# A change to a kernel

A Trainium2 kernel in raw Bass. Each change is traced through the code before it is run; then its result is given, and at the end why.

## The inputs

From the reference program:

~~~python
D_MODEL = 1024
BATCH = 1
SEQ = 512
DEPTH = 2
N_MIXERS = 2
EPS = 1e-6
M_HEADS = 8
M_QK_DIM = D_MODEL // (2 * M_HEADS)
M_V_DIM = D_MODEL // M_HEADS
M_CHUNK = 64
GATE_CAP = 15.0
M_IN = 2 * M_HEADS * M_QK_DIM + M_HEADS * M_V_DIM + D_MODEL + 2 * M_HEADS
A_HEAD_DIM = 64
A_Q_HEADS = D_MODEL // A_HEAD_DIM
A_KV_HEADS = 2
A_GROUP = A_Q_HEADS // A_KV_HEADS
WINDOW = 128
A_BLOCK = 128
A_IN = (A_Q_HEADS + 2 * A_KV_HEADS) * A_HEAD_DIM
D_FF = int(math.ceil(8 * D_MODEL / 3 / 128)) * 128
CONV_W = 3
N_MLSTM_LAYERS = (DEPTH + 1) // 2
N_ATTN_LAYERS = DEPTH // 2
kernel_name = "hybrid_mlstm_swa_sink_convffn"
_drawn_inputs = setup_inputs
def setup_inputs(seed: int = 0) -> dict:
    key = jax.random.key(seed)
    ks = jax.random.split(key, 24)
    nrm = lambda k, shape, s: jax.random.normal(k, shape, jnp.float32) * s
    LM, LA = N_MLSTM_LAYERS, N_ATTN_LAYERS
    f_bias = jnp.broadcast_to(jnp.linspace(3.0, 6.0, M_HEADS), (LM, M_HEADS)) + nrm(ks[2], (LM, M_HEADS), 0.1)
    i_bias = nrm(ks[3], (LM, M_HEADS), 0.1)
    gain = lambda k: 1.0 + nrm(k, (DEPTH, D_MODEL), 0.02)
    return {
        "x": nrm(ks[0], (BATCH, SEQ, D_MODEL), 1.0),
        "m_w_in": nrm(ks[1], (LM, D_MODEL, M_IN), D_MODEL ** -0.5),
        "m_gate_bias": jnp.stack([i_bias, f_bias], axis=1),
        "m_head_norm": 1.0 + nrm(ks[4], (LM, M_HEADS * M_V_DIM), 0.02),
        "m_w_out": nrm(ks[5], (LM, M_HEADS * M_V_DIM, D_MODEL), (M_HEADS * M_V_DIM) ** -0.5),
        "a_w_in": nrm(ks[6], (LA, D_MODEL, A_IN), D_MODEL ** -0.5),
        "a_b_in": nrm(ks[7], (LA, A_IN), 0.02),
        "a_sinks": nrm(ks[8], (LA, A_Q_HEADS), 0.5),
        "a_w_out": nrm(ks[9], (LA, A_Q_HEADS * A_HEAD_DIM, D_MODEL), (A_Q_HEADS * A_HEAD_DIM) ** -0.5),
        "a_b_out": nrm(ks[10], (LA, D_MODEL), 0.02),
        "norm_mix_pre": gain(ks[11]),
        "norm_mix_post": gain(ks[12]),
        "norm_ffn_pre": gain(ks[13]),
        "norm_ffn_post": gain(ks[14]),
        "f_w_up": nrm(ks[15], (DEPTH, D_MODEL, 2 * D_FF), D_MODEL ** -0.5),
        "f_conv_w": nrm(ks[16], (DEPTH, CONV_W, D_FF), CONV_W ** -0.5),
        "f_conv_b": nrm(ks[17], (DEPTH, D_FF), 0.02),
        "f_w_down": nrm(ks[18], (DEPTH, D_FF, D_MODEL), D_FF ** -0.5),
    }
def setup_inputs(seed=0):
    import zlib
    import numpy as np
    out = dict(_drawn_inputs(seed))
    spreads = {}
    factors = {'m_head_norm': 2.68, 'a_sinks': 7.666, 'norm_ffn_post': 3.2, 'f_conv_b': 3.316}
    for name, (base, spread) in spreads.items():
        noise = np.random.default_rng([zlib.crc32(name.encode()), seed]).standard_normal(out[name].shape)
        drawn = base * np.exp(spread * noise) if base else spread * noise
        out[name] = __import__('jax').numpy.asarray(drawn.astype(out[name].dtype))
    for name, factor in factors.items():
        out[name] = (out[name] * factor).astype(out[name].dtype)
    return out
~~~

## The kernel

This version passes the check below. Parts that the changes do not touch are left out, as marked.

~~~python
from contextlib import ExitStack
import concourse.bass as bass
from concourse import mybir
F32 = mybir.dt.float32
F32R = mybir.dt.float32r
BF16 = mybir.dt.bfloat16
ALU = mybir.AluOpType
ACT = mybir.ActivationFunctionType
AX = mybir.AxisListType
P = 128
EPS = 1e-6
GATE_CAP = 15.0
# ... lines 13 to 15 left out
CREDIT = 4
def trunk(nc, x, m_w_in, m_gate_bias, m_head_norm, m_w_out, a_w_in, a_b_in, a_sinks, a_w_out,
          a_b_out, norm_mix_pre, norm_mix_post, norm_ffn_pre, norm_ffn_post, f_w_up, f_conv_w,
          f_conv_b, f_w_down, out):
    S, D = x.shape[1], x.shape[2]
    NB = S // P
    KT = D // P
    FF = f_w_down.shape[1]
    FT = FF // P
    MH = m_gate_bias.shape[2]
    DK, DV = D // (2 * MH), D // MH
    DH = 64
    QH = a_sinks.shape[1]
    KVH = (a_w_in.shape[2] // DH - QH) // 2
    HALF = 512
    ROWS = 2 * MH
    NS = 2 * NB
    HG = MH // 2
    AG = 4
    ASTEPS = QH // AG
    assert NB == 4 and KT == 8 and FT == 22 and MH == 8 and DV == P and DK == 64 and KVH == 2
    QK_UNITS, V_UNITS, O_UNITS = 2 * MH * DK // P, MH * DV * D // (P * D), D // P
# ... lines 38 to 40 left out
    G_V = G_QK + QK_UNITS
    G_O = G_V + V_UNITS
    G_MOUT = G_O + O_UNITS
    G_UP = [G_MOUT + KT, 0]
    G_DOWN = [G_UP[0] + 2 * FT, 0]
    G_AIN = G_DOWN[0] + FT
    A_UNITS = (QH + 2 * KVH) * DH // P
    A_TILE = [0, 1, 2, 3, KT, KT + 1, 4, 5, 6, 7]
    G_AOUT = G_AIN + A_UNITS
    G_UP[1] = G_AOUT + KT
    G_DOWN[1] = G_UP[1] + 2 * FT
    SLOT = [7] + [n % 4 for n in range(QK_UNITS + V_UNITS + O_UNITS)]
    FFN_SLOTS = [4 + n % 4 for n in range(2 * FT)] + [n % 2 for n in range(FT - TAIL)]
    FFN_SLOTS += list(range(4, 4 + TAIL))
    SLOT += [(k + 4) % 8 for k in range(KT)] + FFN_SLOTS
    SLOT += [n % 4 for n in range(A_UNITS)] + [4, 5, 6, 7, 2, 3, 0, 1] + FFN_SLOTS
    DMAS = [1] * len(SLOT)
    for q in [G_GATE] + [G_AIN + n for n in range(A_UNITS) if A_TILE[n] < KT]:
# ... lines 59 to 63 left out
    def counted(g):
        return g + 1 + CREDIT
    with ExitStack() as ctx:
        def sb(name, shape, dt=F32):
            return ctx.enter_context(nc.sbuf_tensor(name, shape, dt))
        def sem(name):
            return ctx.enter_context(nc.semaphore(name))
        ps = ctx.enter_context(nc.psum_tensor("ps", [P, 8, HALF], F32))
        raw = sb("raw", [P, 4, D])
        w_hi = sb("w_hi", [P, 8, D], F32R)
        w_lo = sb("w_lo", [P, 8, D], F32R)
        act_hi = sb("act_hi", [P, KT, S], F32R)
        act_lo = sb("act_lo", [P, KT, S], F32R)
# ... lines 77 to 83 stand in the diff
        ones = sb("ones", [P, 1])
        band = sb("band", [P, 2 * P])
        u_rows = sb("u_rows", [MH, S])
        junk = sb("junk", [P, HG, P], BF16)
        stat = sb("stat", [P, 2, 4])
        eps_col = sb("eps_col", [P, 1])
        VECS = 2 * 4 * FT + MH + A_UNITS
        vecs = sb("vecs", [P, VECS])
        taps = [vecs[:, l * 4 * FT:(l + 1) * 4 * FT].rearrange("p (j f) -> p j f", j=4) for l in range(2)]
        head_norm = vecs[:, 8 * FT:8 * FT + MH]
        a_bias = vecs[:, 8 * FT + MH:VECS]
        gate_b = sb("gate_b", [P, 2])
        hn_half = sb("hn_half", [P, MH])
        gt = sb("gt", [P, NB, 4, MH])
# ... lines 98 to 120 stand in the diff
        va = arena[:, 20 * KB:22 * KB].rearrange("p (c f) -> p c f", c=NB)
        sc = arena[:, 22 * KB:30 * KB].rearrange("p (b j k) -> p b j k", b=2, j=AG)
        p_t = arena[:, 30 * KB:38 * KB].rearrange("p (b j k) -> p b j k", b=2, j=AG)
        o_tok = arena[:, 38 * KB:46 * KB].rearrange("p (b f) -> p b f", b=2)
        b_out = arena[:, 60 * KB:64 * KB]
        hid = arena[:, 0:44 * KB].rearrange("p (f t) -> p f t", f=FT)
        cv = arena[:, 44 * KB:48 * KB].rearrange("p (b t) -> p b t", b=2)
        tmp = arena[:, 48 * KB:52 * KB]
        zn = arena[:, 52 * KB:60 * KB].rearrange("p (b f) -> p b f", b=2)
        hid_pair = [[w[:, 2, j * HALF:(j + 1) * HALF] for w in (w_hi, w_lo)] for j in range(2)]
        raw_in = [sem(f"raw_in{i}") for i in range(4)]
        w_hi_done, w_lo_done, w_used = sem("w_hi_done"), sem("w_lo_done"), sem("w_used")
        x_in = [sem(f"x_in{i}") for i in range(NB)]
        gain_in = sem("gain_in")
        vec_in, const_in, bout_in = sem("vec_in"), sem("const_in"), sem("bout_in")
# ... lines 136 to 141 left out
        zn_done, zt_done, z_hi, z_lo = sem("zn_done"), sem("zt_done"), sem("z_hi"), sem("z_lo")
# ... lines 143 to 148 left out
        v_mm, v_done = sem("v_mm"), sem("v_done")
        row_ready = sem("row_ready")
        row_act = sem("row_act")
        u_mm, e_raw, e_exp, st_mm, w_done, n_mm, num_done, c_done, sq_done = (
            sem(n) for n in ("u_mm", "e_raw", "e_exp", "st_mm", "w_done", "n_mm", "num_done",
                             "c_done", "sq_done"))
# ... lines 155 to 163 left out
        def values(half, b):
            return (w_used, counted(G_V + 4 * half + 3)) if b == NB - 1 else (v_mm, 3 * half + b + 1)
        def products(n):
            last = [G_MOUT + KT, G_DOWN[0] + FT, G_AOUT + KT, G_DOWN[1] + FT][n // NB] - 1
            return (w_used, counted(last)) if n % NB == NB - 1 else (y_done, n - n // NB + 1)
# ... lines 169 to 180 left out
                    ("out", NB - 1, 3), ("y", NB - 1), ("post", NB - 1), ("pre", NB - 1),
                    ("turn", "norm", NB - 1, 0), ("turn", "norm", NB - 1, 1)]
        AT_STEPS = NB * ASTEPS
        WORK = [[w for w in block_work(s) if w[2 if w[0] == "turn" else 1] >= 0]
                for s in range(AT_STEPS + 2)]
        TURNS = [w for ws in WORK for w in ws if w[0] == "turn"]
        def turn_of(what, b, half):
# ... lines 188 to 193 stand in the diff
        OUT_SPLITS = {0: [0, 1], 1: [2, 3], 2: [4], 3: [5, 6], 4: [7]}
        LAST = TURNS[-2:]
        def unit(slot):
            return (w_hi[:, slot].rearrange("p (k c) -> p k c", k=KT),
                    w_lo[:, slot].rearrange("p (k c) -> p k c", k=KT))
        block = ctx.enter_context(nc.Block())
        @block.sync
        def _(sp):
            def load(g, src, dst=None):
                s = SLOT[g] % 4
                dst = raw[:, s] if dst is None else dst
                nc.sync.dma_start(dst, src).then_inc(raw_in[s], 16)
            def load_free(g):
                last = [q for q in range(g) if SLOT[q] % 4 == SLOT[g] % 4]
                if last:
                    sp.wait_ge(w_lo_done, counted(last[-1]))
# ... lines 210 to 214 left out
            for b in range(NB):
# ... lines 216 to 218 left out
                if b == 1:
                    w_k = m_w_in[0].rearrange("(k p) n -> p k n", p=P)
                    wg = raw[:, 3].rearrange("p (k c) -> p k c", k=KT)
# ... lines 222 to 227 left out
            def load_qk(n):
                load_free(G_QK + n)
                load(G_QK + n, w_k[:, :, n * P:(n + 1) * P],
                     raw[:, SLOT[G_QK + n] % 4].rearrange("p (k c) -> p k c", k=KT))
# ... lines 232 to 273 left out
            def ffn_loads(l):
# ... lines 275 to 281 left out
                with sp.Fori(1, FT // 2) as i:
                    for j in range(4):
                        sp.wait_ge(w_lo_done, i * 4 + counted(up + j - 4))
# ... lines 285 to 290 left out
                with sp.Fori(1, (FT - TAIL) // 2) as i:
                    for j in range(2):
                        sp.wait_ge(w_lo_done, i * 2 + counted(down + j - 2))
# ... lines 294 to 330 left out
        def _(pool):
            nc.gpsimd.memset(raw[:, 3], 0.0).then_inc(pool_done, 1)
            nc.gpsimd.memset(ident[:], 1.0).then_inc(pool_done, 1)
            nc.gpsimd.memset(causal[:], 0.0).then_inc(pool_done, 1)
            nc.gpsimd.memset(band[:], 0.0).then_inc(pool_done, 1)
            nc.gpsimd.memset(ones[:], 1.0).then_inc(w_used, CREDIT)
# ... lines 337 to 348 left out
            nc.gpsimd.tensor_scalar(hn_half[:], head_norm, 0.5, None, ALU.mult).then_inc(pool_done, 1)
            pool.wait_ge(pool_done, 9)
            for n in range(O_UNITS):
                pool.wait_ge(o_tanh, n + 1)
                nc.gpsimd.tensor_scalar(o_sig[:, n], o_sig[:, n], hn_half[:, n:n + 1], hn_half[:, n:n + 1],
                                        ALU.mult, ALU.add).then_inc(o_done, 1)
        @block.scalar
        def _(act):
            chain = [0]
            def link(ins):
                chain[0] += 1
                ins.then_inc(act_chain, 1)
                act.wait_ge(act_chain, chain[0])
# ... lines 362 to 371 left out
            def norm_post(n, b, bank, biased=False):
                if biased:
                    act.wait_ge(yb_done, b + 1)
                    src = tmp
                else:
                    act.wait_ge(*products(n))
                    src = ps[:, bank:bank + 2].rearrange("p a f -> p (a f)")
# ... lines 379 to 392 left out
            def norm_hi(n, b, bank):
                act.wait_ge(zt_done, n + 1)
                nc.scalar.copy(act_hi[:, :, b * P:(b + 1) * P],
                               ps[:, bank:bank + 2].rearrange("p a (k t) -> p (a k) t", t=P))\
# ... lines 397 to 415 left out
            link(nc.scalar.activation(rows[:, 0], ps[0:MH, 0], ACT.Tanh, scale=1.0 / GATE_CAP,
                                      bias=gate_b[0:MH, 1:2]))
            link(nc.scalar.activation(rows[:, 1], ps[32:32 + MH, 0], ACT.Tanh, scale=1.0 / GATE_CAP,
                                      bias=gate_b[32:32 + MH, 1:2]))
            link(nc.scalar.activation(rows[:, 1], rows[:, 1], ACT.Exp, scale=-GATE_CAP))
            nc.scalar.preload_act_table_set(LN_EXP_SET)
            nc.scalar.activation(rows[:, 2], rows[:, 1], ACT.Ln, scale=1.0, bias=1.0)\
                .then_inc(row_act, 1)
            nc.scalar.preload_act_table_set(EXP_TANH_SET)
            for n in range(4, QK_UNITS):
                split_hi(G_QK + n)
            act.wait_ge(row_ready, 2)
            for c in range(NB):
                cs = slice(c * P, (c + 1) * P)
                nc.scalar.activation(rows[:, 5, cs], rows[:, 4, cs], ACT.Exp,
                                     bias=u_rows[:, (c + 1) * P - 1:(c + 1) * P])
                nc.scalar.activation(rows[:, 6, cs], u_rows[:, cs], ACT.Exp,
                                     bias=decay[:, 0, c:c + 1])
            nc.scalar.activation(decay[:, 2], decay[:, 1], ACT.Exp)
            nc.scalar.activation(rows[:, 7], rows[:, 3], ACT.Exp, scale=-1.0).then_inc(row_act, 1)
            def squares(s):
                c, g = s // 2, s % 2
                act.wait_ge(num_done, s + 1)
                if s >= 1:
# ... lines 440 to 446 stand in the diff
                split_hi(G_V + n)
            act.wait_ge(gt_done, 1)
            def gated_hi(c, half):
                act.wait_ge(gated_done, 2 * c + half + 1)
                ks = slice(4 * half, 4 * half + 4)
                nc.scalar.copy(act_hi[:, ks, c * P:(c + 1) * P], gated[:, ks]).then_inc(op_hi, 1)
            def rms_heads(n, cols):
                act.wait_ge(fac_dve, n)
                link(nc.scalar.activation(fac[:, 1, cols], fac[:, 1, cols], ACT.Ln, scale=1.0 / DV,
# ... lines 456 to 458 left out
            for s in range(NS):
                act.wait_ge(e_raw, s + 1)
                nc.scalar.activation(ew[:, s % 2], ew[:, s % 2], ACT.Exp).then_inc(e_exp, 1)
                if s < NS - 1:
                    split_hi(G_O + s + 1)
                else:
                    squares(s - 1)
                    nc.scalar.preload_act_table_set(LN_EXP_SET)
                    rms_heads(1, slice(0, (NB - 1) * MH))
# ... lines 468 to 471 left out
                nc.scalar.activation(o_sig[:, s], ps[:, 6 + s % 2], ACT.Tanh, scale=0.5)\
# ... lines 473 to 479 left out
            for k in range(5, KT):
                split_hi(G_MOUT + k)
            squares(NS - 1)
            rms_heads(2, slice((NB - 1) * MH, NB * MH))
# ... lines 484 to 623 left out
        def _(dve):
            chain = [0]
            def link(ins):
                chain[0] += 1
                ins.then_inc(dve_chain, 1)
                dve.wait_ge(dve_chain, chain[0])
            def split_lo(g):
                s = SLOT[g]
                dve.wait_ge(w_hi_done, g + 1)
                nc.vector.tensor_tensor(w_lo[:, s], raw[:, s % 4], w_hi[:, s].bitcast(F32),
                                        ALU.subtract).then_inc(w_lo_done, 1)
            gains_in = [0]
            def norm_post(n, b, bank, biased=False):
                y = tmp if biased else ps[:, bank:bank + 2].rearrange("p a f -> p (a f)")
# ... lines 638 to 640 left out
                if n == 4 * NB - 1:
                    for half in range(2):
                        hs = slice(half * HALF, (half + 1) * HALF)
                        link(nc.vector.scalar_tensor_tensor(tmp[:, hs], y[:, hs], stat[:, b % 2, 1:2],
                                                            g_post[:, hs], ALU.mult, ALU.mult))
                        nc.vector.tensor_tensor(h[:, b, hs], h[:, b, hs], tmp[:, hs], ALU.add)\
                            .then_inc(h_done, 1)
                    return
                link(nc.vector.scalar_tensor_tensor(tmp, y, stat[:, b % 2, 1:2], g_post[:], ALU.mult, ALU.mult))
                nc.vector.tensor_tensor(h[:, b], h[:, b], tmp, ALU.add).then_inc(h_done, 1)
            def add_bias(b):
# ... lines 652 to 654 left out
                nc.vector.tensor_tensor(tmp, ps[:, 6:8].rearrange("p a f -> p (a f)"), b_out, ALU.add)\
                    .then_inc(yb_done, 1)
            def norm_pre(n, b):
# ... lines 658 to 660 left out
                nc.vector.scalar_tensor_tensor(zn[:, b % 2], h[:, b], stat[:, b % 2, 3:4], g_pre[:],
                                               ALU.mult, ALU.mult).then_inc(zn_done, 1)
            def norm_lo(n, b, bank):
                dve.wait_ge(z_hi, n + 1)
                nc.vector.tensor_tensor(act_lo[:, :, b * P:(b + 1) * P],
                                        ps[:, bank:bank + 2].rearrange("p a (k t) -> p (a k) t", t=P),
                                        act_hi[:, :, b * P:(b + 1) * P].bitcast(F32),
                                        ALU.subtract).then_inc(z_lo, 1)
            def gains(n):
                gains_in[0] += n
# ... lines 671 to 677 stand in the diff
            norm_pre(0, 0)
            norm_pre(1, 1)
            norm_lo(0, 0, 0)
            split_lo(G_GATE)
            norm_pre(2, 2)
            norm_lo(1, 1, 2)
            norm_pre(3, 3)
# ... lines 685 to 691 left out
            nc.vector.tensor_scalar(gate_b[0:MH, 1:2], gate_b[0:MH, 0:1], 1.0 / GATE_CAP, None, ALU.mult)
            nc.vector.tensor_scalar(gate_b[32:32 + MH, 1:2], gate_b[32:32 + MH, 0:1], 1.0 / GATE_CAP, None,
                                    ALU.mult).then_inc(row_ready, 1)
            def copy_qk(n):
                dve.wait_ge(w_used, counted(G_QK + n))
                nc.vector.tensor_copy(qk_t[:, n], ps[:, 1 + n % 2]).then_inc(pj_used, 1)
            copy_qk(0)
            dve.wait_ge(row_act, 1)
            link(nc.vector.tensor_scalar(rows[:, 0], rows[:, 0], GATE_CAP, None, ALU.mult))
            link(nc.vector.tensor_scalar(rows[:, 1], rows[:, 2], -1.0, None, ALU.mult))
            link(nc.vector.tensor_tensor_scan(rows[:, 3], rows[:, 1], rows[:, 0], 0.0, ALU.add, ALU.max))
            for c in range(NB):
                cs = slice(c * P, (c + 1) * P)
                ins = nc.vector.tensor_tensor_scan(rows[:, 2, cs], rows[:, 1, cs], zrow[:, cs], 0.0,
                                                   ALU.add, ALU.add)
            link(ins)
            nc.vector.tensor_tensor(rows[:, 4], rows[:, 0], rows[:, 2], ALU.subtract)
            link(nc.vector.tensor_tensor(u_rows[:], rows[:, 2], rows[:, 3], ALU.subtract))
            m_c = rows[:, 3].rearrange("p (c t) -> p c t", t=P)
            u_c = u_rows[:].rearrange("p (c t) -> p c t", t=P)
            link(nc.vector.tensor_copy(decay[:, 0, 1:], m_c[:, 0:NB - 1, P - 1]))
            nc.vector.tensor_tensor(decay[:, 1], u_c[:, :, P - 1], decay[:, 0], ALU.add)\
                .then_inc(row_ready, 1)
            for n in range(1, QK_UNITS):
# ... lines 716 to 723 left out
            nc.vector.tensor_tensor(dsel[:], decay[:, 2].unsqueeze(1).to_broadcast([MH, MH, NB]),
                                    ident[0:MH, 0:MH].unsqueeze(2).to_broadcast([MH, MH, NB]),
                                    ALU.mult).then_inc(dsel_done, 1)
            split_lo(G_V + 1)
            dve.wait_ge(tr_mm, 1)
            link(nc.vector.tensor_copy(gt[:].rearrange("p c q h -> p (c q h)"), ps[:, 0, 0:NB * 4 * MH]))
            dve.wait_ge(dec_mm, 1)
            link(nc.vector.tensor_copy(decay_all[:].rearrange("p h c -> p (h c)"),
# ... lines 732 to 737 stand in the diff
                    pass
# ... lines 739 to 746 stand in the diff
                        kw[:, c].rearrange("p (h d) -> p h d", h=MH),
                        ps[:, 1 + c % 2].rearrange("p (h d) -> p h d", h=MH),
# ... lines 749 to 762 stand in the diff
                for t in range(HG):
                    hd = 2 * t + g
                    ins = nc.vector.scalar_tensor_tensor(
                        ew[:, s % 2, t], ps[:, 0, t * P:(t + 1) * P], gt[:, c, 0, hd:hd + 1], causal[:],
                        ALU.add, ALU.min)
                ins.then_inc(e_raw, 1)
            def weigh(s):
                dve.wait_ge(e_exp, s + 1)
                dve.wait_ge(st_mm, s + 1)
                nc.vector.scalar_tensor_tensor(
                    ew[:, s % 2].rearrange("p t q -> p (t q)"), ps[:, 1], DK ** -0.5,
                    ew[:, s % 2].rearrange("p t q -> p (t q)"), ALU.mult, ALU.mult).then_inc(w_done, 1)
            def state(s):
                c, g = s // 2, s % 2
                if c == NB - 1:
# ... lines 778 to 816 stand in the diff
                link(nc.vector.reciprocal(fac[:, 0, cols], dm[:, c0:c1].rearrange("p c h -> p (c h)")))
                link(nc.vector.tensor_tensor(fac[:, 2, cols], fac[:, 0, cols], fac[:, 0, cols], ALU.mult))
                nc.vector.tensor_tensor(fac[:, 1, cols], fac[:, 2, cols],
                                        s2[:, c0:c1].rearrange("p c h -> p (c h)"),
                                        ALU.mult).then_inc(fac_dve, 1)
# ... lines 822 to 828 stand in the diff
                dve.wait_ge(ht_mm, c + 1)
                dve.wait_ge(o_done, 4 * half + 4)
                ks = slice(4 * half, 4 * half + 4)
                if c >= 1:
                    dve.wait_ge(op_lo, 2 * c - 1 + half)
                nc.vector.tensor_tensor(gated[:, ks], ps[:, 2 * (c % 2) + half]
                                        .rearrange("p (k t) -> p k t", t=P),
                                        o_sig[:, ks, c * P:(c + 1) * P], ALU.mult).then_inc(gated_done, 1)
            def gated_lo(c, half):
                dve.wait_ge(op_hi, 2 * c + half + 1)
                ks = slice(4 * half, 4 * half + 4)
                nc.vector.tensor_tensor(act_lo[:, ks, c * P:(c + 1) * P], gated[:, ks],
# ... lines 841 to 863 left out
            for k in range(5, KT):
# ... lines 865 to 891 left out
            def ffn(l):
                up, down = G_UP[l], G_DOWN[l]
                def lo_pair(i, t):
                    for q in range(2):
                        s = (2 * t + q) % 4
                        dve.wait_ge(w_hi_done, i * 4 + (up + 2 * t + q + 1))
                        nc.vector.tensor_tensor(w_lo[:, 4 + s], raw[:, s], w_hi[:, 4 + s].bitcast(F32),
                                                ALU.subtract).then_inc(w_lo_done, 1)
                def conv(i, t):
# ... lines 901 to 903 left out
                    nc.vector.scalar_tensor_tensor(cv[:, t, 1:], ps[:, 2 * t, 0:S - 1],
                                                   taps[l][:, 1, bass.ds(f, 1)], cv[:, t, 1:],
                                                   ALU.mult, ALU.add).then_inc(cv1, 1)
                    dve.wait_ge(cv1, i * 2 + n)
                    nc.vector.scalar_tensor_tensor(cv[:, t, 2:], ps[:, 2 * t, 0:S - 2],
                                                   taps[l][:, 0, bass.ds(f, 1)], cv[:, t, 2:],
                                                   ALU.mult, ALU.add).then_inc(cv2, 1)
                    dve.wait_ge(silu_done, i * 2 + n)
                    dve.wait_ge(w_used, i * 4 + counted(up + 2 * t + 1))
                    nc.vector.tensor_tensor(hid[:, bass.ds(f, 1)].rearrange("p a t -> p (a t)"),
                                            ps[:, 2 * t + 1], cv[:, t], ALU.mult).then_inc(hid_done, 1)
# ... lines 915 to 931 left out
                with dve.Fori(0, (FT - TAIL) // 2 - 1) as i:
                    for j in range(2):
                        dve.wait_ge(w_hi_done, i * 2 + (down + 2 + j + 1))
                        nc.vector.tensor_tensor(w_lo[:, j], raw[:, j], w_hi[:, j].bitcast(F32),
                                                ALU.subtract).then_inc(w_lo_done, 1)
# ... lines 937 to 960 left out
            def add_a_bias(n, part=0, lo=0, hi=S):
# ... lines 962 to 967 left out
                nc.vector.tensor_scalar(dst[:, lo:hi], ps[:, a_bank(n), lo:hi],
                                        a_bias[:, t:t + 1], None, ALU.add).then_inc(pj_used, 1)
# ... lines 970 to 996 left out
            def normalised(s):
# ... lines 998 to 1003 left out
                nc.vector.tensor_tensor(
                    o, ps[:, 4, 0:AG * DH].rearrange("p (j d) -> p j d", j=AG),
                    asm[:, b, 5].unsqueeze(2).to_broadcast([P, AG, DH]), ALU.mult).then_inc(o_tok_done, 1)
# ... lines 1007 to 1054 left out
        def _(pe):
            def three(dst, pairs):
                n = len(pairs)
                for i, (lh, ll, rh, rl) in enumerate(pairs):
                    nc.tensor.matmul(dst, lh, rh, start=(i == 0), stop=False)
                    nc.tensor.matmul(dst, lh, rl, start=False, stop=False)
                    last = nc.tensor.matmul(dst, ll, rh, start=False, stop=(i == n - 1))
# ... lines 1062 to 1076 left out
            def gate_or_qk(g, lo, hi):
                pe.wait_ge(z_lo, hi // P)
                pe.wait_ge(w_lo_done, counted(g))
# ... lines 1080 to 1099 left out
            def v_unit(n):
                g, half, kp = G_V + n, n // 4, n % 4
                s = SLOT[g]
                pe.wait_ge(w_lo_done, counted(g))
                for b in range(NB):
                    if half == 1 and kp == 0:
                        pe.wait_ge(v_done, b + 1)
# ... lines 1107 to 1120 left out
            for c in range(NB):
                for q in range(4):
                    o0 = (c * 4 + q) * MH
                    ins = nc.tensor.transpose(ps[:, 0, o0:o0 + MH], rows[:, 4 + q, c * P:(c + 1) * P],
                                              ident[0:MH, 0:MH])
            ins.then_inc(tr_mm, 1)
            pe.wait_ge(dsel_done, 1)
            nc.tensor.matmul(ps[:, 3, 0:MH * NB], ones[0:MH, 0:1].to_broadcast([MH, P]), dsel[:].rearrange("p h c -> p (h c)"),
                             start=True, stop=True).then_inc(dec_mm, 1)
            v_unit(1)
            for n in range(2, V_UNITS):
                c = n - 2
                if c < NB:
                    if c >= 2:
                        pe.wait_ge(kw_done, c - 1)
                    else:
                        pe.wait_ge(pj_used, QK_UNITS)
                    for t in range(HG):
                        ins = nc.tensor.transpose(ps[:, 1 + c % 2, t * P:(t + 1) * P],
                                                  qk_t[:, HG + t, c * P:(c + 1) * P], ident[:])
                    ins.then_inc(kt_mm, 1)
                v_unit(n)
            def decays(s):
                c, g = s // 2, s % 2
                cs = slice(c * P, (c + 1) * P)
                if s >= 1:
                    pe.wait_ge(w_done, s)
                for t in range(HG):
                    hd = 2 * t + g
                    ins = nc.tensor.matmul(ps[:, 0, t * P:(t + 1) * P],
                                           ident[0:MH, hd:hd + 1].to_broadcast([MH, P]),
                                           u_rows[:, cs], start=True, stop=True)
                ins.then_inc(u_mm, 1)
                pr = slice(g * DK, (g + 1) * DK)
                for t in range(HG):
                    ins = nc.tensor.matmul(ps[:, 1, t * P:(t + 1) * P], qk_t[pr, HG + t, cs],
                                           qk_t[pr, t, cs], start=True, stop=True)
                ins.then_inc(st_mm, 1)
            def combine(s):
                c, g = s // 2, s % 2
                cs = slice(c * P, (c + 1) * P)
                pr = slice(g * DK, (g + 1) * DK)
                if s >= 1:
                    pe.wait_ge(num_done, s)
                    k = min(s, NS - 2)
# ... lines 1166 to 1189 stand in the diff
                pe.wait_ge(hs_done, c + 1)
                if c == 1:
                    pe.wait_ge(num_done, NS)
                if c >= 2:
# ... lines 1194 to 1200 stand in the diff
            pe.wait_ge(v_done, 2 * NB)
            decays(0)
            for s in range(NS):
                g = G_O + s
                pe.wait_ge(w_lo_done, counted(g))
                if s >= 2:
                    pe.wait_ge(o_tanh, s - 1)
# ... lines 1208 to 1216 left out
            def out_part(c, bank, g0, ks, last):
                cs = slice(c * P, (c + 1) * P)
                for k in ks:
                    s = SLOT[g0 + k]
                    for half in range(2):
                        hs = slice(half * HALF, (half + 1) * HALF)
                        dst = ps[:, bank + half]
                        nc.tensor.matmul(dst, act_hi[:, k, cs], w_hi[:, s, hs], start=(k == 0), stop=False)
                        nc.tensor.matmul(dst, act_hi[:, k, cs], w_lo[:, s, hs], start=False, stop=False)
                        ins = nc.tensor.matmul(dst, act_lo[:, k, cs], w_hi[:, s, hs], start=False,
                                               stop=(k == KT - 1))
                    if last:
                        ins.then_inc(w_used, 1)
                if not last and k == KT - 1:
                    ins.then_inc(y_done, 1)
            def out_block(c, bank, ks):
                for k in ks:
                    pe.wait_ge(op_lo, 2 * c + k // 4 + 1)
                    pe.wait_ge(w_lo_done, counted(G_MOUT + k))
                    out_part(c, bank, G_MOUT, [k], c == NB - 1)
            for c in range(NB):
# ... lines 1238 to 1241 left out
                bank = 4 + 2 * (c % 2)
                out_block(c, bank, range(6))
                if c >= 1:
                    turn_norm(NB + c - 1, c - 1, 10 - bank)
                out_block(c, bank, range(6, KT))
            def ffn(l, blocks_done, turn_last):
                up, down = G_UP[l], G_DOWN[l]
                blocks_done(NB // 2)
                for n in range(4):
                    pe.wait_ge(w_lo_done, counted(up + n))
# ... lines 1252 to 1257 left out
                with pe.Fori(1, FT // 2) as i:
                    for t in range(2):
                        pe.wait_ge(hid_done, i * 2 + (l * FT + t + 1))
                        pe.wait_ge(w_lo_done, i * 4 + counted(up + 2 * t))
                        project(4 + 2 * t, 2 * t).then_inc(w_used, 1)
                        pe.wait_ge(w_lo_done, i * 4 + counted(up + 2 * t + 1))
# ... lines 1264 to 1272 left out
                for j in range(2):
                    pe.wait_ge(w_lo_done, counted(down + j))
# ... lines 1275 to 1281 left out
                with pe.Fori(0, (FT - TAIL) // 2 - 1) as i:
                    for j in range(2):
                        pe.wait_ge(w_lo_done, i * 2 + counted(down + 2 + j))
# ... lines 1285 to 1289 left out
                for b in range(NB):
                    for s in range(TAIL):
                        if b == 0:
                            n = FT - TAIL + s
                            pe.wait_ge(w_lo_done, counted(down + n))
# ... lines 1295 to 1307 left out
            for n, lo, hi in [(n, 0, S // 2) for n in range(4)] + [(n, S // 2, S) for n in range(4)] \
# ... lines 1309 to 1311 left out
                pe.wait_ge(w_lo_done, counted(g))
                if n >= 4:
                    pe.wait_ge(pj_used, QK_UNITS + n - 1)
# ... lines 1315 to 1320 left out
            def turn_values():
                pe.wait_ge(pj_used, QK_UNITS + 6)
# ... lines 1323 to 1326 left out
            def scores(s):
                blk, n = s // ASTEPS, GROUPS[s % ASTEPS]
                g = n * AG // KT
                pr = slice(g * DH, (g + 1) * DH)
                if s >= 1:
                    pe.wait_ge(mx_done, s)
                pe.wait_ge(pj_used, QK_UNITS + (5 if s < 2 else A_UNITS if s < 6 else A_UNITS + 4))
# ... lines 1334 to 1366 left out
            def turn(what, b, half):
# ... lines 1368 to 1375 left out
                src = o_tok[:, b % 2] if what == "out" else zn[:, b % 2]
# ... lines 1377 to 1381 left out
            for n in range(6, A_UNITS):
                pe.wait_ge(w_lo_done, counted(G_AIN + n))
                if n == 9:
                    pe.wait_ge(pj_used, QK_UNITS + 7)
                project(SLOT[G_AIN + n], a_bank(n), 0, S // 2).then_inc(qb_mm, 1)
            turn_values()
            for s in range(AT_STEPS + 2):
# ... lines 1389 to 1393 left out
                for i, w in enumerate(WORK[s]):
                    if w[0] == "turn" and w not in LAST:
                        turn(*w[1:])
                    if w[0] == "out":
                        b, q = w[1], w[2]
                        pe.wait_ge(t_lo, turn_of("out", b, q // 2) + 1)
                        if q == 0:
                            if b == 0:
                                pe.wait_ge(w_lo_done, counted(G_AOUT + KT - 1))
                                pe.wait_ge(pj_used, QK_UNITS + A_UNITS + 4)
# ... lines 1404 to 1408 left out
                if s < 4:
                    pe.wait_ge(pj_used, QK_UNITS + A_UNITS + s // 3)
# ... lines 1411 to 1435 left out
~~~

## The check

Each version is built for the chip and then run in the instruction-level simulator with its race detector on. The run must end, and the outputs must be finite and agree with the reference within bounds. A version can fail by a data race, a semaphore race, a deadlock, NaN or inf, wrong values, a read of memory that it has not written, or a refusal by the build. The simulator fills memory that was never written with NaN and refuses most reads of bytes that still belong to an earlier tile.

## Change 1, to the kernel above

~~~diff
--- before.py
+++ after.py
@@ -77,7 +77,7 @@
         h = sb("h", [P, NB, D])
         g_post = sb("g_post", [P, D])
         g_pre = sb("g_pre", [P, D])
-        arena = sb("arena", [P, 64 * 256 + 16])
+        arena = sb("arena", [P, 64 * 256 + 40])
         KB = 256
         ident = sb("ident", [P, P])
         causal = sb("causal", [P, P])
@@ -98,23 +98,29 @@
         dm = sb("dm", [P, NB, MH])
         s2 = sb("s2", [P, NB, MH])
         fac = sb("fac", [P, 3, NB * MH])
-        dtmp = sb("dtmp", [P, 3, HG])
+        dtmp = sb("dtmp", [P, HG])
         decay_all = sb("decay_all", [P, MH, NB])
         decay = sb("decay", [MH, 3, NB])
         dsel = sb("dsel", [MH, MH, NB])
         sink = sb("sink", [P, QH])
         asm = sb("asm", [P, 2, 6, AG])
-        v_tok = arena[:, 0:16 * KB].rearrange("p (c f) -> p c f", c=NB)
-        o_sig = arena[:, 16 * KB:32 * KB].rearrange("p (k t) -> p k t", k=KT)
-        rows = arena[0:MH, 16 * KB:32 * KB].rearrange("p (r t) -> p r t", r=8)
-        qk_t = arena[:, 32 * KB:48 * KB].rearrange("p (k t) -> p k t", k=QK_UNITS)
-        kw = arena[:, 48 * KB:56 * KB].rearrange("p (c f) -> p c f", c=NB)
-        ew = arena[:, 56 * KB:60 * KB].rearrange("p (b t q) -> p b t q", b=2, t=HG)
-        itmp = arena[:, 60 * KB:62 * KB].rearrange("p (t q) -> p t q", t=HG)
+        DV1 = DV + 1
+        V = NB * MH * DV1
+        v_tok = arena[:, 0:V].rearrange("p (c h v) -> p c h v", c=NB, h=MH)
+        o_sig = arena[:, V:V + 16 * KB].rearrange("p (k t) -> p k t", k=KT)
+        rows = arena[0:MH, V:V + 16 * KB].rearrange("p (r t) -> p r t", r=8)
         zrow = rows[:, 5]
-        vec_rows = arena[:, 60 * KB:60 * KB + 3 * P].rearrange("p (r f) -> p r f", r=3)
-        C = arena[:, 62 * KB:62 * KB + HG * (DV + 1)].rearrange("p (t q) -> p t q", t=HG)
-        gated = arena[:, 32 * KB:36 * KB].rearrange("p (k t) -> p k t", k=KT)
+        Q = V + 16 * KB
+        qk_t = arena[:, Q:Q + 16 * KB].rearrange("p (k t) -> p k t", k=QK_UNITS)
+        gated = arena[:, Q:Q + 4 * KB].rearrange("p (k t) -> p k t", k=KT)
+        K = Q + 16 * KB
+        kw = arena[:, K:K + 8 * KB].rearrange("p (c f) -> p c f", c=NB)
+        E = K + 8 * KB
+        ew = arena[:, E:E + 4 * KB].rearrange("p (b t q) -> p b t q", b=2, t=HG)
+        vec_rows = arena[:, E:E + 3 * P].rearrange("p (r f) -> p r f", r=3)
+        I = E + 4 * KB
+        itmp = arena[:, I:I + HG * DV1].rearrange("p (t q) -> p t q", t=HG)
+        C = arena[:, I + HG * DV1:I + 2 * HG * DV1].rearrange("p (t q) -> p t q", t=HG)
         q_t = arena[:, 0:16 * KB].rearrange("p (k t) -> p k t", k=KT)
         k_t = arena[:, 16 * KB:18 * KB]
         v_t = arena[:, 18 * KB:20 * KB]
@@ -188,6 +194,13 @@
             return TURNS.index(("turn", what, b, half))
         def turn_bank(n):
             return 5 if n < len(TURNS) - 6 else n - (len(TURNS) - 6)
+        def head(bank, place, t, pr=slice(None)):
+            bank, t = (bank, t) if t < HG - 1 else (5, place)
+            return ps[pr, bank, t * DV1:(t + 1) * DV1]
+        def heads(bank, place, pr=slice(None)):
+            three = ps[pr, bank, 0:(HG - 1) * DV1].rearrange("p (t v) -> p t v", v=DV1)
+            last = head(bank, place, HG - 1, pr).unsqueeze(1)
+            return [(slice(0, HG - 1), three), (slice(HG - 1, HG), last)]
         def a_bank(n):
             return (0, 1, 2, 3, 2, 3, 5, 6, 7, 5)[n]
         GROUPS = [0, 2, 1, 3]
@@ -440,7 +453,7 @@
                     act.wait_ge(sq_done, s)
                 for t in range(HG):
                     hd = 2 * t + g
-                    ins = nc.scalar.activation(junk[:, t], v_tok[:, c, hd * DV:(hd + 1) * DV],
+                    ins = nc.scalar.activation(junk[:, t], v_tok[:, c, hd, 0:DV],
                                                ACT.Square, accum_out=s2[:, c, hd:hd + 1])
                 ins.then_inc(sq_done, 1)
             for n in range(V_UNITS + 1):
@@ -671,7 +684,7 @@
                 dve.wait_ge(gain_in, 16 * gains_in[0])
             link(nc.vector.memset(eps_col[:], EPS))
             nc.vector.memset(zrow, 0.0)
-            nc.vector.memset(C[:], 0.0).then_inc(w_lo_done, CREDIT)
+            nc.vector.memset(v_tok[:, :, :, DV:DV1], 1.0).then_inc(w_lo_done, CREDIT)
             link(nc.vector.memset(decay[:, 0, 0:1], 0.0))
             nc.vector.memset(junk[:, 0, 0:2], 0.0).then_inc(hid_done, 2)
             gains(1)
@@ -732,6 +745,10 @@
                                        ps[:, 3, 0:MH * NB]))
             nc.vector.tensor_scalar(gt[:, :, 2], gt[:, :, 2], DK ** -0.5, None, ALU.mult)\
                 .then_inc(gt_done, 1)
+            def copy_v(half, b):
+                dve.wait_ge(*values(half, b))
+                nc.vector.tensor_copy(v_tok[:, b, 4 * half:4 * half + 4, 0:DV],
+                                      ps[:, 4 + b].rearrange("p (h v) -> p h v", v=DV)).then_inc(v_done, 1)
             for n in range(2, V_UNITS):
                 split_lo(G_V + n)
                 if n % 2 == 1 or n == 4:
@@ -739,8 +756,7 @@
                 c = n - 2
                 if n == 4:
                     for b in range(NB - 1):
-                        dve.wait_ge(*values(0, b))
-                        nc.vector.tensor_copy(v_tok[:, b, 0:HALF], ps[:, 4 + b]).then_inc(v_done, 1)
+                        copy_v(0, b)
                 if c < NB:
                     dve.wait_ge(kt_mm, c + 1)
                     nc.vector.tensor_tensor(
@@ -749,14 +765,12 @@
                         gt[:, c, 1].unsqueeze(2).to_broadcast([P, MH, DK]), ALU.mult)\
                         .then_inc(kw_done, 1)
                 if n == 4:
-                    dve.wait_ge(*values(0, NB - 1))
-                    nc.vector.tensor_copy(v_tok[:, NB - 1, 0:HALF], ps[:, 3 + NB]).then_inc(v_done, 1)
+                    copy_v(0, NB - 1)
             dve.wait_ge(gt_done, 1)
             for b in range(NB):
-                dve.wait_ge(*values(1, b))
                 if b == 1:
                     split_lo(G_O)
-                nc.vector.tensor_copy(v_tok[:, b, HALF:], ps[:, 4 + b]).then_inc(v_done, 1)
+                copy_v(1, b)
             def weights(s):
                 c, g = s // 2, s % 2
                 dve.wait_ge(u_mm, s + 1)
@@ -778,39 +792,38 @@
                     return
                 pr = slice(g * DK, (g + 1) * DK)
                 dve.wait_ge(n_mm, s + 1)
-                new = ps[pr, 4].rearrange("p (t v) -> p t v", t=HG)
+                news = heads(4, 2, pr)
                 if c == 0:
-                    nc.vector.tensor_copy(C[pr, :, 0:DV], new)
-                    nc.vector.tensor_copy(C[pr, :, DV], ps[pr, 5, 8:8 + HG]).then_inc(c_done, 1)
-                    return
-                dec = decay_all[pr, g::2, c].unsqueeze(2).to_broadcast([DK, HG, DV + 1])
-                link(nc.vector.tensor_tensor(C[pr], C[pr], dec, ALU.mult))
-                nc.vector.tensor_tensor(C[pr, :, 0:DV], C[pr, :, 0:DV], new, ALU.add)
-                nc.vector.tensor_tensor(C[pr, :, DV], C[pr, :, DV], ps[pr, 5, 8:8 + HG], ALU.add)\
-                    .then_inc(c_done, 1)
+                    for ts, new in news:
+                        ins = nc.vector.tensor_copy(C[pr, ts], new)
+                else:
+                    dec = decay_all[pr, g::2, c].unsqueeze(2).to_broadcast([DK, HG, DV1])
+                    link(nc.vector.tensor_tensor(C[pr], C[pr], dec, ALU.mult))
+                    for ts, new in news:
+                        ins = nc.vector.tensor_tensor(C[pr, ts], C[pr, ts], new, ALU.add)
+                ins.then_inc(c_done, 1)
             def outputs(s):
                 c, g = s // 2, s % 2
                 dve.wait_ge(n_mm, s + 1)
-                num = v_tok[:, c].rearrange("p (t two v) -> p t two v", two=2, v=DV)[:, :, g]
-                intra = ps[:, 2].rearrange("p (t v) -> p t v", t=HG)
-                if c == 0:
-                    link(nc.vector.tensor_copy(dtmp[:, 0], ps[:, 5, 0:HG]))
-                    src = intra
-                else:
+                out = v_tok[:, c].rearrange("p (t two) v -> p t two v", two=2)[:, :, g]
+                if c > 0:
                     s_inter = gt[:, c, 2, g::2]
-                    nc.vector.tensor_tensor(itmp[:], ps[:, 3].rearrange("p (t v) -> p t v", t=HG),
-                                            s_inter.unsqueeze(2).to_broadcast([P, HG, DV]), ALU.mult)
-                    link(nc.vector.tensor_tensor(dtmp[:, 1], ps[:, 5, 4:4 + HG], s_inter, ALU.mult))
-                    link(nc.vector.tensor_tensor(dtmp[:, 0], ps[:, 5, 0:HG], dtmp[:, 1], ALU.add))
-                link(nc.vector.scalar_tensor_tensor(dtmp[:, 2], dtmp[:, 0], -1.0, dtmp[:, 0],
-                                                    ALU.mult, ALU.max))
-                nc.vector.tensor_tensor(dm[:, c, g::2], dtmp[:, 2], gt[:, c, 3, g::2], ALU.max)
-                if c == 0:
-                    ins = nc.vector.tensor_copy(num, intra)
-                else:
-                    ins = nc.vector.tensor_tensor(num, intra, itmp[:], ALU.add)
+                    for ts, inter in heads(3, 1):
+                        n = ts.stop - ts.start
+                        ins = nc.vector.tensor_tensor(
+                            itmp[:, ts], inter, s_inter[:, ts].unsqueeze(2).to_broadcast([P, n, DV1]),
+                            ALU.mult)
+                    link(ins)
+                for ts, intra in heads(2, 0):
+                    if c > 0:
+                        ins = nc.vector.tensor_tensor(out[:, ts], intra, itmp[:, ts], ALU.add)
+                    else:
+                        ins = nc.vector.tensor_copy(out[:, ts], intra)
                 ins.then_inc(num_done, 1)
                 dve.wait_ge(num_done, s + 1)
+                den = out[:, :, DV]
+                link(nc.vector.scalar_tensor_tensor(dtmp[:], den, -1.0, den, ALU.mult, ALU.max))
+                link(nc.vector.tensor_tensor(dm[:, c, g::2], dtmp[:], gt[:, c, 3, g::2], ALU.max))
             def head_factors(n, c0, c1):
                 cols = slice(c0 * MH, c1 * MH)
                 dve.wait_ge(sq_done, 2 * c1)
@@ -822,7 +835,7 @@
                 dve.wait_ge(fac_act, n)
                 link(nc.vector.tensor_tensor(fac[:, 0, cols], fac[:, 0, cols], fac[:, 1, cols], ALU.mult))
             def scale_heads(c):
-                hv = v_tok[:, c].rearrange("p (h v) -> p h v", h=MH)
+                hv = v_tok[:, c, :, 0:DV]
                 f = fac[:, 0, c * MH:(c + 1) * MH].unsqueeze(2).to_broadcast([P, MH, DV])
                 nc.vector.tensor_tensor(hv, hv, f, ALU.mult).then_inc(hs_done, 1)
             def gate_heads(c, half):
@@ -1166,24 +1179,16 @@
                     pe.wait_ge(c_done, k)
                 if c > 0:
                     for t in range(HG):
-                        nc.tensor.matmul(ps[:, 3, t * P:(t + 1) * P], qk_t[pr, t, cs], C[pr, t, 0:DV],
-                                         start=True, stop=True)
-                        nc.tensor.matmul(ps[:, 5, 4 + t:5 + t], qk_t[pr, t, cs], C[pr, t, DV:DV + 1],
-                                         start=True, stop=True)
+                        nc.tensor.matmul(head(3, 1, t), qk_t[pr, t, cs], C[pr, t], start=True, stop=True)
                 if c < NB - 1:
                     for t in range(HG):
                         hd = 2 * t + g
-                        kws = kw[:, c, hd * DK:(hd + 1) * DK]
-                        nc.tensor.matmul(ps[pr, 4, t * P:(t + 1) * P], kws,
-                                         v_tok[:, c, hd * DV:(hd + 1) * DV], start=True, stop=True)
-                        nc.tensor.matmul(ps[pr, 5, 8 + t:9 + t], kws, ones[:, 0:1], start=True, stop=True)
+                        nc.tensor.matmul(head(4, 2, t, pr), kw[:, c, hd * DK:(hd + 1) * DK],
+                                         v_tok[:, c, hd], start=True, stop=True)
                 pe.wait_ge(w_done, s + 1)
                 for t in range(HG):
-                    hd = 2 * t + g
-                    nc.tensor.matmul(ps[:, 2, t * P:(t + 1) * P], ew[:, s % 2, t],
-                                     v_tok[:, c, hd * DV:(hd + 1) * DV], start=True, stop=True)
-                    ins = nc.tensor.matmul(ps[:, 5, t:t + 1], ew[:, s % 2, t], ones[:, 0:1], start=True,
-                                           stop=True)
+                    ins = nc.tensor.matmul(head(2, 0, t), ew[:, s % 2, t], v_tok[:, c, 2 * t + g],
+                                           start=True, stop=True)
                 ins.then_inc(n_mm, 1)
             def turn_heads(c):
                 bank = 2 * (c % 2)
@@ -1194,7 +1199,7 @@
                     pe.wait_ge(gated_done, 2 * (c - 1))
                 for k in range(KT):
                     ins = nc.tensor.transpose(ps[:, bank + k // 4, (k % 4) * P:(k % 4 + 1) * P],
-                                              v_tok[:, c, k * P:(k + 1) * P], ident[:])
+                                              v_tok[:, c, k, 0:DV], ident[:])
                 ins.then_inc(ht_mm, 1)
             pe.wait_ge(kw_done, NB)
             pe.wait_ge(gt_done, 1)
~~~

### Trace

1. The diff, in order.
- Arena grows to 16424 floats per partition.
- `dtmp` shrinks to [P, HG]. `v_tok` becomes [P, 4, 8, 129], and every mLSTM view after it gets a new offset. `vec_rows` moves from the `itmp` region to the `ew` region.
- `head`/`heads` place t = 0..2 in the named bank and t = 3 in bank 5.
- `squares`, `scale_heads` and `turn_heads` index `v_tok` by head.
- The C memset becomes a ones memset of `v_tok[..., DV]`, with the same increment of `w_lo_done` by CREDIT.
- `copy_v` replaces the v copies.
- `state` and `outputs` take 129-wide heads, and the denominator comes from column 128.
- `combine` issues one matmul per head instead of two.

2. Offsets in floats. V = 4·8·129 = 4128. `o_sig` and `rows` take 4128..8224, `qk_t` 8224..12320, `kw` 12320..14368, `ew` 14368..15392, `itmp` 15392..15908 and C 15908..16424. The end equals the arena size exactly, so nothing runs out of bounds.

3. SBUF total per partition in bytes.
- Large tensors: raw 16384, w_hi and w_lo 65536, act pair 32768, h 16384, gains 8192, arena 65696; the sum is 204960.
- Small tensors: ident 512, causal 512, ones 4, band 1024, u_rows 2048, junk 1024, stat 32, eps 4, vecs 776, gate_b 8, hn_half 32, gt 512, dm and s2 256, fac 384, dtmp 16, decay_all 128, decay 48, dsel 128, sink 64, asm 192; the sum is 7704.
- The total is 212664. The Trainium skill's SBUF page leaves about 208 KiB = 212992 bytes. Rounding the small ones up to 32 bytes adds about 112, which still fits.

4. PSUM placement. `head(2,0,t)` takes bank 2 columns 0..387 for t = 0..2. For t = 3 it takes bank 5 columns 0..129. Places 1 and 2 take bank 5 at 129..258 and 258..387. All stay below 512, so no matmul crosses a bank. Every matmul here has `start=True, stop=True`, so clearing written bits across bank 5 destroys no open accumulation group. The PSUM page says bits are cleared, not data, so the neighbours in bank 5 keep their values.

5. Can PE write bank 5 while VectorE reads it? `combine(s)` waits `num_done >= s` and `c_done >= min(s, 6)`.
- s = 0: there is no earlier reader.
- s = 3: outputs 0..2 and states 0..2 are complete.
- s = 7: num_done is 7 and c_done is 6, which is all the states there are, since c = 3 returns early.
- `num_done` now rides on the t = 3 read of bank 5, the last PSUM read of `outputs`. The bank 2 read stands before it on VectorE's strict FIFO, and the inter reads are linked. In `state`, `c_done` likewise rides on the last head. VectorE reads the banks again only after `n_mm >= s+1`, which the final intra matmul raises. The banks alternate by semaphore.

6. C without its memset. For c = 0, `tensor_copy(C[pr, ts], new)` covers t = 0..2 and then t = 3, 129 columns each, for both partition halves. PE reads `C[pr, t]` only for c > 0, when c_done has passed 2. No unwritten byte is read.

7. The ones column. The memset stands before the first split and credits `w_lo_done`; every PE reader of `v_tok` waits on a `counted` value or on `v_done`, both later on VectorE. `copy_v` writes 0:DV only. `outputs` overwrites column 128 of heads of parity g after `n_mm >= s+1`, and `combine(s+1)` with the other parity or the next chunk reads different heads. For s = 0, heads 0, 2, 4, 6 are replaced while s = 1 reads 1, 3, 5, 7. The sum of weights against ones equals the former denominator, and decay and scaling apply to column 128 as to the others.

8. Denominator order. `den` is read after `dve.wait_ge(num_done, s + 1)`, and the abs and max steps are each linked. ScalarE's `squares` reads columns 0:DV at the same time, but both are reads. `scale_heads` writes 0:DV after the factors, which wait `sq_done`.

9. Later overlays. `tmp` (12288..13312) now covers the last 32 floats of `qk_t` as well as `kw`; these are dead by the out-projection. `b_out` (15360..16384) adds the last 32 floats of `ew`. Its load is left out, but the old range held `itmp`, whose last read in `outputs(7)` follows `n_mm` 8 and so the last `ew` read. A load that was ordered against `itmp` is ordered against `ew`.

10. The moved `vec_rows`. Old: floats 15360..15744. New: `arena[:, E:E + 3 * P]` = 14368..14752. Does any early view lie there? `zn = arena[:, 52 * KB:60 * KB]` is 13312..15360, and its b = 1 half is 14336..15360. The whole of `vec_rows` therefore lies inside `zn[:, 1]`; before, it began exactly where `zn` ends.

11. Early users of `zn[:, 1]`: `norm_pre(1, 1)` and `norm_pre(3, 3)` write it at the kernel's start, and PE transposes it for blocks 1 and 3. `vec_rows` is also filled early, since `vecs` feeds `hn_half` on GpSimd before the o gates. In the old layout its fill needed no order against `zn`, as its next owner was `itmp`, far later. The diff adds no wait around the fill or its transposes. The load lines are left out, so a late issue behind `load_free` waits on `w_lo_done` could order them, but no printed line does. If the load is issued beside the x loads, the DMA write and VectorE's zn writes hit the same bytes unordered.

12. Weighing. PSUM packing, denominators, ones and space all close. The one open access is the DMA into `vec_rows` under `zn[:, 1]`. It is possible rather than proved, because the load's place is not printed. The forecast is a data race there first, with passing nearly as likely.

Verdict before the run: it fails with a data race (chance of passing: 44 in 100).

### Result

The version failed with a data race.

~~~text
RaceCondition: Single-core race (core 0)
WRITE(arena) without proper synchronization with prior op READ(arena) which is PE instruction #9, but this WRITE is only synchronized with PE instructions through #8. The current op is SDMA packets on HWDGE queue of SP (qSPDynamicHW) engines 0,1,2,3,4,5,6,7,8,9,10 (#14 on engine 0).
Prior Instruction I-2678 :  PE Matmult wait:S[zn_done]>=2 out=[dt.float32@ps_set+1024:[[4096, 128], [1, 128]]] in=[dt.float32@ident_set:[[128, 128], [1, 128]], dt.float32@arena_set+14336:[[16424, 128], [1, 128]]] start_tensor_calc=True stop_tensor_calc=True is_transpose=True tile_size=(128, 128) tile_position=(0, 0) 
Current Instruction I-68 :  SP DMACopy out=[dt.float32@arena_set+14368:[[16424, 66], [1, 128]]] in=[dt.float32@in_f_conv_w_set:[[128, 66], [1, 128]]] queue=qSPDynamicHW mode=Copy oob_is_err=True cce_op=AluOpType.bypass single_packet=False ant_dge_precooked=True  update:S[vec_in]+=16
~~~

## Trying a fix

Steps 10 and 11 found it: SP's `f_conv_w` DMA (I-68) writes `vec_rows` from 14368 while PE's transpose (I-2678) reads `zn[:, 1]` from 14336. A repair must supply bytes outside `zn`; `itmp`'s region, the pre-change host, starts at 15392 and needs no wait.

~~~diff
--- before.py
+++ after.py
@@ -118,6 +118,6 @@
         E = K + 8 * KB
         ew = arena[:, E:E + 4 * KB].rearrange("p (b t q) -> p b t q", b=2, t=HG)
-        vec_rows = arena[:, E:E + 3 * P].rearrange("p (r f) -> p r f", r=3)
         I = E + 4 * KB
+        vec_rows = arena[:, I:I + 3 * P].rearrange("p (r f) -> p r f", r=3)
         itmp = arena[:, I:I + HG * DV1].rearrange("p (t q) -> p t q", t=HG)
         C = arena[:, I + HG * DV1:I + 2 * HG * DV1].rearrange("p (t q) -> p t q", t=HG)
~~~

`vec_rows` becomes 15392..15776, past the end of `zn` at 15360 and inside `itmp` (15392..15908), which `outputs` first writes at chunk 1. No space is added and no count moves. The remaining risk is a fault hidden behind this early race: `tmp` over the tail of `qk_t`, `b_out` over the tail of `ew`, or bank 5. The printed orders cover these, though the `b_out` load is left out, so passing is likely. Chance of passing: 83 in 100.

The patched version passed the check.

The run confirms that the overlap was the fault and that the `itmp` floats are free at the load; the patched version was not run on a chip. The patch cures, adds no wait and gives up nothing. "A repair must supply bytes outside `zn`" is too strong: a load that waits for the transposes of `zn[:, 1]` in blocks 1 and 3 could also do, though the load's place and the readers of `vec_rows` are left out. "The printed orders cover these" is partly a guess, since the `b_out` load is left out.

## Why change 1 failed

The rule that decides comes from the check's message: a DMA's write needs an order after earlier reads of the same bytes. Before the change disjoint ranges protected these lines, so no wait was needed. The Trainium skill's overview calls unsynchronised access to the same memory a real hazard: on a chip the DMA could replace normalised activations before PE reads them, so harm is possible (not run).

The trace in hindsight. The forecast was right. Step 10 decided it, with the correct overlap; step 11 rested on left-out load lines, and the message settles that doubt. The step named VectorE's writes as the DMA's partner; the message reports the PE transpose.

Step 5 is false in "s = 0: there is no earlier reader". `copy_v` reads `ps[:, 4 + b]`, so banks 4 and 5 had VectorE readers; `pe.wait_ge(v_done, 2 * NB)` before `decays(0)` closes it.

The byte total 212664 in step 3 recounts correctly, but its rounding does not: rounding the small tensors up to 32 bytes adds 136 bytes, not about 112, and 212800 still fits. The patched version, which keeps the packing, the ones column and the arena size, meets no fault there in the simulator.

To carry over. When views of a shared arena are re-based, compare each moved view's new range with every other view, moved or not. Where two share bytes, ask what orders the writes of each, a DMA's included, against the reads and writes of the other.
